# A change to a kernel

A Trainium2 kernel in raw Bass. Each change is traced through the code before it is run; then its result is given, and at the end why.

## The inputs

From the reference program:

~~~python
D_MODEL = 1024
BATCH = 1
SEQ = 1024
DEPTH = 2
N_A_LAYERS = DEPTH // 2
N_B_LAYERS = DEPTH - N_A_LAYERS
MEM_TOKENS = 256
MEM_HEADS = 4
MEM_HEAD_DIM = 64
MEM_WIDTH = MEM_HEADS * MEM_HEAD_DIM
CONV_CH = D_MODEL - MEM_WIDTH
CONV_WIDTH = 31
MIX_WIDTH_A = CONV_CH + MEM_WIDTH
SB_HEADS = 4
SB_HEAD_DIM = 128
SB_WIDTH = SB_HEADS * SB_HEAD_DIM
MIX_WIDTH_B = SB_WIDTH + MEM_WIDTH
Q_BLOCK = 128
N_GROUPS = 4
EXPERTS_PER_GROUP = 4
EXPERT_TOP_K = 2
EXPERT_HIDDEN = D_MODEL // 8
EPS = 1e-6
kernel_name = "yoco_conformer_stickbreak_hmoe"
_drawn_inputs = setup_inputs
def setup_inputs(seed: int = 0) -> dict:
    key = jax.random.key(seed)
    ks = jax.random.split(key, 25)
    f32 = jnp.float32
    def nrm(k, shape, scale):
        return jax.random.normal(k, shape, f32) * scale
    def gain(k, shape):
        return 1.0 + 0.02 * jax.random.normal(k, shape, f32)
    n_a, n_b = N_A_LAYERS, N_B_LAYERS
    return {
        "x": nrm(ks[0], (BATCH, SEQ, D_MODEL), 1.0),
        "mem": nrm(ks[1], (BATCH, MEM_TOKENS, D_MODEL), 1.0),
        "mem_norm_g": gain(ks[2], (D_MODEL,)),
        "mix_norm_g": gain(ks[3], (DEPTH, D_MODEL)),
        "ffn_norm_g": gain(ks[4], (DEPTH, D_MODEL)),
        "w_in_a": nrm(ks[5], (n_a, D_MODEL, 2 * CONV_CH + MEM_WIDTH), D_MODEL ** -0.5),
        "conv_w": nrm(ks[6], (n_a, CONV_WIDTH, CONV_CH), CONV_WIDTH ** -0.5),
        "conv_ln_g": gain(ks[7], (n_a, CONV_CH)),
        "conv_ln_b": nrm(ks[8], (n_a, CONV_CH), 0.02),
        "w_out_a": nrm(ks[9], (n_a, MIX_WIDTH_A, D_MODEL), 0.5 * MIX_WIDTH_A ** -0.5),
        "w_in_b": nrm(ks[10], (n_b, D_MODEL, SB_WIDTH + MEM_WIDTH), D_MODEL ** -0.5),
        "sb_q_norm_g": gain(ks[11], (n_b, SB_HEAD_DIM)),
        "w_out_b": nrm(ks[12], (n_b, MIX_WIDTH_B, D_MODEL), 0.5 * MIX_WIDTH_B ** -0.5),
        "kv_norm_g": gain(ks[13], (D_MODEL,)),
        "w_kv": nrm(ks[14], (D_MODEL, 2 * SB_WIDTH), D_MODEL ** -0.5),
        "sb_k_norm_g": gain(ks[15], (SB_HEAD_DIM,)),
        "w_mem_kv": nrm(ks[16], (DEPTH, D_MODEL, 2 * MEM_WIDTH), D_MODEL ** -0.5),
        "mem_q_norm_g": gain(ks[17], (DEPTH, MEM_HEAD_DIM)),
        "mem_k_norm_g": gain(ks[18], (DEPTH, MEM_HEAD_DIM)),
        "router_g_w": nrm(ks[19], (DEPTH, D_MODEL, N_GROUPS), D_MODEL ** -0.5),
        "router_g_b": nrm(ks[20], (DEPTH, N_GROUPS), 0.01),
        "router_e_w": nrm(ks[21], (DEPTH, N_GROUPS, D_MODEL, EXPERTS_PER_GROUP), D_MODEL ** -0.5),
        "router_e_b": nrm(ks[22], (DEPTH, N_GROUPS, EXPERTS_PER_GROUP), 0.01),
        "moe_w_in": nrm(ks[23], (DEPTH, N_GROUPS, EXPERTS_PER_GROUP, D_MODEL, 2 * EXPERT_HIDDEN), D_MODEL ** -0.5),
        "moe_w_down": nrm(ks[24], (DEPTH, N_GROUPS, EXPERTS_PER_GROUP, EXPERT_HIDDEN, D_MODEL), EXPERT_HIDDEN ** -0.5),
    }
def setup_inputs(seed=0):
    import zlib
    import numpy as np
    out = dict(_drawn_inputs(seed))
    spreads = {}
    factors = {'mem_norm_g': 8.0,
     'mix_norm_g': 2.948,
     'conv_ln_b': 2.67,
     'sb_q_norm_g': 6.098,
     'kv_norm_g': 4.382,
     'sb_k_norm_g': 5.515,
     'mem_q_norm_g': 8.0,
     'mem_k_norm_g': 8.0,
     'router_g_b': 4.481,
     'router_e_b': 3.387}
    for name, (base, spread) in spreads.items():
        noise = np.random.default_rng([zlib.crc32(name.encode()), seed]).standard_normal(out[name].shape)
        drawn = base * np.exp(spread * noise) if base else spread * noise
        out[name] = __import__('jax').numpy.asarray(drawn.astype(out[name].dtype))
    for name, factor in factors.items():
        out[name] = (out[name] * factor).astype(out[name].dtype)
    return out
~~~

## The kernel

This version passes the check below. Parts that the changes do not touch are left out, as marked.

~~~python
from contextlib import ExitStack
import numpy as np
import concourse.bass as bass
from concourse import mybir
F32 = mybir.dt.float32
F32R = mybir.dt.float32r
BF16 = mybir.dt.bfloat16
I32 = mybir.dt.int32
ALU = mybir.AluOpType
ACT = mybir.ActivationFunctionType
AX = mybir.AxisListType.X
P = 128
D = 1024
T = 1024
TT = T // P
KT = D // P
MEM = 256
MT = MEM // P
MH, MHD = 4, 64
MW = MH * MHD
CC = D - MW
# ... lines 22 to 26 left out
SW = SH * SHD
G, EPG, HID = 4, 4, 128
EPS = 1e-6
WC = 256
MTILE = 256
NMT = (T - G) // MTILE + G
NSUB = NMT * MTILE // P
NSTEP = NMT * EPG
BIG = 1.0e30
CHUNKS = [("mem", l, c) for l in range(2) for c in range(2)]
# ... lines 37 to 43 left out
CH = {k: n for n, k in enumerate(CHUNKS)}
RAW = 3
SLOT, PREV = [], []
RSLOT, RPREV = [], []
_last, _turn = {}, 0
for _n, (_kind, _l, _c) in enumerate(CHUNKS):
    _inmoe = _kind in ("in", "dn")
    _turn = (_turn + 1) % (3 if _inmoe else 2)
    SLOT.append(_turn)
    if _turn == 2 and (_kind, _c) in (("in", 0), ("in", 1), ("dn", 0)) and _last.get(2, -1) < CH[("wo", _l, 3)]:
        PREV.append(CH[("wo", _l, 3)])
    else:
        PREV.append(_last.get(_turn, -1))
    _last[_turn] = _n
_last, _turn = {}, 0
for _n, (_kind, _l, _c) in enumerate(CHUNKS):
    _turn = (_turn + 1) % (3 if _kind in ("in", "dn") else 2)
    RSLOT.append(_turn)
    RPREV.append(_last.get(_turn, -1))
# ... lines 63 to 69 stand in the diff
JOBS = []
def _nt(name, tiles, lo):
    return [((name, t, h), lo) for t in range(tiles) for h in range(2)]
def _moe_jobs(l):
    out = [(("x", l, 0, h), True) for h in range(4)]
    for s in range(NSTEP + 1):
        i, e = divmod(s, EPG)
# ... lines 77 to 115 left out
def trunk(nc, a, out):
    ctx = ExitStack()
    with ctx:
        def sb(name, shape, dt=F32, stack=ctx):
            return stack.enter_context(nc.sbuf_tensor(name, shape, dt))
        sems = {}
        def sem(name):
            if name not in sems:
                sems[name] = ctx.enter_context(nc.semaphore(name))
            return sems[name]
# ... lines 126 to 144 left out
        mkT = sb("mkT", [P, 2, 2, 2 * MEM])
# ... lines 146 to 154 left out
        tokid = sb("tokid", [P, TT])
# ... lines 156 to 169 left out
        mx = sb("mx", [P, TT, 4])
# ... lines 171 to 173 left out
        idx = sb("idx", [P, NSUB], I32)
        slot_i = sb("slot_i", [P, TT], I32)
        gates = sb("gates", [P, NSUB, 4])
        grp = sb("grp", [P, 8], I32)
        A = region("region_a", [("hth_a", [P, 6, T], F32R), ("htl_a", [P, 6, T], F32R)],
                   [("xth", [P, 2, KT, MTILE], F32R), ("xtl", [P, 2, KT, MTILE], F32R), ("ath", [P, 2, 2 * P], F32R),
                    ("atl", [P, 2, 2 * P], F32R), ("xg", [P, 2, D], F32)],
                   [("yg", [P, TT, D], F32)])
# ... lines 182 to 184 left out
        C = region("region_c", [("X", [P, TT, D], F32)],
                   [("qmT0", [P, 2, T], F32), ("pb0", [P, 2, D], F32), ("pt0", [P, 2, D], F32), ("on0", [P, 2, MW], F32),
                    ("sg", [P, 2, 512], F32)],
                   [("qT", [P, SH, T], F32), ("qmT1", [P, 2, T], F32), ("hb2", [P, 2048], F32)],
                   [("pad_c", [P, SH, T], F32), ("lt", [P, 3, 512], F32), ("sp", [P, 3, 512], F32)])
        E = region("region_e", [("memb", [P, MT, D], F32), ("mth", [P, KT, MEM], F32R), ("mtl", [P, KT, MEM], F32R),
                    ("cwr", [CW + 2, CC], F32), ("gr", [8, P], F32), ("mkraw", [P, 2, MT, MW], F32)],
# ... lines 192 to 198 stand in the diff
        C["pt1"] = C["hb2"][:, D:2 * D].rearrange("p (o n) -> p o n", o=1)
        PS = ctx.enter_context(nc.psum_tensor("PS", [P, 8, 512], F32))
        def bank(n):
            return PS[:, n, :]
        def banks(n):
            return PS[:, n:n + 2, :].rearrange("p a b -> p (a b)")
# ... lines 205 to 208 left out
        def wraw(n):
            return wraw_[RSLOT[n]] if RSLOT[n] < 2 else E["wraw2"]
        def width(n):
            kind, l, _ = CHUNKS[n]
            return 1024 if kind == "dn" else 6 * WC if (kind, l) == ("wo", 1) else 2048
# ... lines 214 to 217 left out
        def halves(name, t, h):
            tok = slice(t * P, t * P + P)
            if name == "nmem":
                return [(0, 4, E["mth"][:, 4 * h:4 * h + 4, tok], E["mtl"][:, 4 * h:4 * h + 4, tok])]
# ... lines 222 to 229 left out
        v_step, a_step, p_step = sem("v_step"), sem("a_step"), sem("p_step")
# ... lines 231 to 235 left out
        HN_CHUNK = {"hm0": ("qm", 0, 0), "hk0": ("kv", 0, 0), "hk1": ("kv", 0, 1), "hq0": ("qs", 1, 0),
                    "hq1": ("qs", 1, 1), "hm1": ("qm", 1, 0)}
        HB_BEFORE = {"nmix0": ("nmem", MT - 1, 1), "ffn0": ("hm0", 1, 1), "nkv": ("ffn0", TT - 1, 1),
# ... lines 239 to 244 stand in the diff
            return C["hb2"] if name == "hq0" else hb
        def chunk_done(eng, n):
            kind, l, c = CHUNKS[n]
# ... lines 248 to 251 left out
            elif kind == "dn":
# ... lines 253 to 255 left out
        def weight_gain(n):
            kind, l, _ = CHUNKS[n]
            return gkv if kind == "kv" else gmix1 if l == 1 and kind in ("qm", "qs") else None
        def lo_made(eng, n):
            if LO_P[n]:
                eng.wait_ge(w_lo_p, LO_P_CNT[n])
            if LO_P[n] < 2048:
# ... lines 263 to 269 left out
        def _(sp):
            def weight_source(n, g=None):
# ... lines 272 to 274 left out
                if kind == "qm":
                    w, at = (a["w_in_a"], 2 * CC) if l == 0 else (a["w_in_b"], SW)
# ... lines 277 to 321 left out
            def store_y(l, i):
# ... lines 323 to 325 left out
                sp.dma_start(dst, E["ysb"][:, i % 2, :, :]).then_inc(sem(f"y_stored{i % 2}"), 16)
            for t in range(MT):
                sp.dma_start(E["memb"][:, t, :], a["mem"][0, t * P:(t + 1) * P, :]).then_inc(sem("mem_in"), 16)
# ... lines 329 to 356 left out
        def _(pool):
            step = [0]
            def link(ins):
                step[0] += 1
# ... lines 361 to 368 stand in the diff
                    if not w:
                        continue
                    pool.wait_ge(w_hi, m + 1)
                    pool.tensor_tensor(wlo(m)[:, 0:w], wraw(m)[:, 0:w], whi(m)[:, 0:w].bitcast(F32),
                                       ALU.subtract).then_inc(w_lo_p, 1)
# ... lines 374 to 383 left out
            link(pool.affine_select(out=negm[:], in_=negm[:], compare_op=ALU.is_gt, fill=-BIG, base=0,
# ... lines 385 to 394 left out
            pool.tensor_copy(tokid[:], iota_i[:, 0:TT]).then_inc(sem("consts"), 1)
            pool.wait_ge(xp_act, 1)
            for c in range(CT):
                advance(CH["glu", 0, c])
                if PE_TAPS[c]:
# ... lines 400 to 405 left out
                    pool.tensor_tensor(d, ident[:].unsqueeze(1).to_broadcast([P, PE_TAPS[c], P]),
                                       cw[:, c, 0:PE_TAPS[c]].unsqueeze(2).to_broadcast([P, PE_TAPS[c], P]), ALU.mult
                                       ).then_inc(sem("diag_ready"), 1)
            for n in range(CH["wo", 0, 0], CH["in", 0, 0]):
                advance(n)
            def moe(l):
                def gather_x(i, sub):
                    if i >= 1:
                        pool.wait_ge(xp_ready, JOB["x", l, i - 1, 2 * sub + 1] + 1)
                    pool.indirect_dma_start(out=A["xg"][:, sub, :], out_offset=None, in_=hn[l],
                                            in_offset=bass.IndirectOffsetOnAxis(ap=idx[:, 2 * i + sub:2 * i + sub + 1], axis=0)
                                            ).then_inc(sem(f"xg_in{sub}"), 16)
                for i in range(2):
                    pool.wait_ge(sem(f"hn_stored{i}"), 16 * (TT // 2) * (l + 1))
# ... lines 420 to 425 stand in the diff
                    if e == 0 and i + 1 < NMT:
                        gather_x(i + 1, 1)
                    if e == 2 and i + 2 < NMT:
                        gather_x(i + 2, 0)
                    advance(CH["in", l, s])
                    if s >= 1:
                        advance(CH["dn", l, s - 1])
                advance(CH["dn", l, NSTEP - 1])
# ... lines 434 to 440 left out
            for n in range(CH["kv", 0, 0], CH["in", 1, 0]):
                advance(n)
            moe(1)
        @block.scalar
        def _(act):
            step = [0]
            def link(ins):
                step[0] += 1
# ... lines 449 to 456 stand in the diff
                    if PREV[m] >= 0:
                        chunk_done(act, PREV[m])
                    w = width(m)
                    gain = weight_gain(m)
                    if gain is None:
                        act.activation(whi(m)[:, 0:w], wraw(m)[:, 0:w], ACT.Copy).then_inc(w_hi, 1)
                    else:
                        act.wait_ge(sem("small_in"), 16 * 15)
                        for k in range(KT):
                            ws = slice(k * WC, (k + 1) * WC)
                            ins = act.activation(whi(m)[:, ws], wraw(m)[:, ws], ACT.Copy, scale=gain[:, k:k + 1])
                        ins.then_inc(w_hi, 1)
            def raw_count(n):
                return sum(32 if CHUNKS[m][0] == "glu" else 16 for m in range(n + 1) if RSLOT[m] == RSLOT[n])
# ... lines 471 to 474 left out
            def load_router(l):
                act.dma_start(rw[:, :, 0:4], a["router_g_w"][l].rearrange("(p k) g -> p k g", k=KT)).then_inc(sem("router_in"), 16)
# ... lines 477 to 482 left out
            def stats(name, source, tiles, ready):
                for t in range(tiles):
# ... lines 485 to 490 left out
                    act.activation(hb[:, 0:D], source(t), ACT.Square, accum_out=ssqx[:, t:t + 1]).then_inc(sem("sq_ready"), 1)
# ... lines 492 to 505 left out
            def tile_copy(key, dst):
                act.wait_ge(pj_ready, TILE[key] + 1)
                b = 2 + TILE[key] % 4
                act.activation(dst, PS[:, b, 0:WC], ACT.Copy).then_inc(pj_a, 1)
            def heads_out(name, gain, dst):
                for pr in range(2):
                    for h in range(2):
                        key = (name, pr, h)
                        act.wait_ge(xp_ready, JOB[key] + 1)
                        act.activation(dst(pr, h), bank(JOB[key] % 2), ACT.Copy, scale=gcol[:, gain:gain + 1]
                                       ).then_inc(xp_act, 1)
            def memory_attention(l):
                pb, pt, nb = C[f"pb{l}"], C[f"pt{l}"], 2 - l
                k0 = 6 if l == 0 else 4
                for t in range(TT + 1):
                    if t < TT:
                        act.wait_ge(sem("s_max"), l * TT + t + 1)
                        if t >= nb:
                            act.wait_ge(xp_ready, JOB["p", l, t - nb, 1] + 1)
                        if (l, t) == (0, 1):
# ... lines 526 to 532 stand in the diff
                            key = ("p", l, t, h)
                            if t >= nb and h == 0:
                                act.wait_ge(sem("pv_ready"), l * TT + t - nb + 1)
                            out_hi(key, [(pt[:, t % nb, h * 512:(h + 1) * 512], bank(JOB[key] % 2))])
                    if t >= 1:
                        key = ("o", l, t - 1)
                        v = bank(JOB[key] % 2)[:, 0:2 * P].rearrange("p (k t) -> p k t", k=2)
# ... lines 540 to 542 left out
            def logits_out(l, h):
                act.wait_ge(sem("lg_ready"), l * TT + 4 * h + 4)
                act.activation(logits_half(h), PS[0:20, 2 + h, :], ACT.Copy).then_inc(sem("lg_out"), 1)
            def router_and_dispatch(l):
                for t in range(TT):
                    act.wait_ge(h_ready, NT_BASE[f"ffn{l}"] + t + 1)
                    act.dma_start(hn[l][t * P:(t + 1) * P, :], hb[:, (t % 2) * D:(t % 2) * D + D]
                                  ).then_inc(sem(f"hn_stored{t % 2}"), 16)
                    for h in range(2):
# ... lines 552 to 554 left out
                        out_hi(key, [(E["rT"][:, t % 2, 4 * h:4 * h + 4, :], half_view(key))])
                    if t == 5:
                        logits_out(l, 0)
# ... lines 558 to 569 stand in the diff
                    i, e = divmod(s, EPG)
                    if s < NSTEP and i + 1 < NMT:
                        x_out(l, i + 1, e)
                    if s >= 1:
                        key = ("act", l, s - 1)
                        out_hi(key, [(A["ath"][:, (s - 1) % 2, :], bank(JOB[key] % 2)[:, 0:2 * P])])
                        if s % EPG == 1 and s > EPG:
                            y_out(l, s // EPG - 1)
                    if s < NSTEP:
                        advance(CH["in", l, s])
                        for sub in range(2):
# ... lines 581 to 583 left out
                            act.activation(E["sgm"][:, s % 2, sub, :], PS[:, 6 + sub, 0:HID],
                                           ACT.Silu).then_inc(sem("silu_ready"), 1)
                    if s >= 1:
                        advance(CH["dn", l, s - 1])
# ... lines 588 to 592 left out
            def y_out(l, i):
                act.wait_ge(sem("down_ready"), l * NSTEP + EPG * (i + 1))
                if i >= 2 or l:
                    wait_stored(l, i)
                act.activation(E["ysb"][:, i % 2, 0, :], banks(2), ACT.Copy).then_inc(sem("y_out_a"), 1)
# ... lines 598 to 604 left out
            act.dma_start(E["cwr"][0:CW, :], a["conv_w"][0]).then_inc(sem("small_in"), 16)
            act.dma_start(E["cwr"][CW:CW + 1, :], a["conv_ln_g"]).then_inc(sem("small_in"), 16)
            act.dma_start(E["cwr"][CW + 1:CW + 2, :], a["conv_ln_b"]).then_inc(sem("small_in"), 16)
# ... lines 608 to 613 left out
            act.dma_start(gkv[:], a["kv_norm_g"].rearrange("(p k) -> p k", k=KT)).then_inc(sem("small_in"), 16)
            act.dma_start(gmix1[:], a["mix_norm_g"][1].rearrange("(p k) -> p k", k=KT)).then_inc(sem("small_in"), 16)
            load_router(0)
            stats("nmem", lambda t: E["memb"][:, t, :], MT, lambda t: act.wait_ge(sem("mem_in"), 16 * MT))
            act.wait_ge(xp_ready, JOB[("cw",)] + 1)
            act.activation(cw[:].rearrange("p c w -> p (c w)"), PS[:, 0, 0:CT * (CW + 2)], ACT.Copy)
            act.activation(gcol[:, 0:6], PS[:, 0, 256:262], ACT.Copy).then_inc(xp_act, 1)
# ... lines 621 to 640 left out
            for c in range(CT):
# ... lines 642 to 644 left out
                        tile_copy(("qm", 0, 0, t), hb[:, t * WC:(t + 1) * WC])
                advance(CH["glu", 0, c])
                for h in range(2):
# ... lines 648 to 651 left out
                    act.activation(C["sg"][:, s % 2, :], bank(3 + 2 * (s % 2)), ACT.Sigmoid).then_inc(sem("sig_ready"), 1)
# ... lines 653 to 658 left out
            for c in range(CT):
# ... lines 660 to 662 left out
                act.activation(C["pb0"][:, c % 2, :], E["cv"][:, c, :], ACT.Square).then_inc(sem("xsq_ready"), 1)
            act.wait_ge(sem("var_used"), CT)
            link(act.activation(C["pt0"][:, 0, :], banks(2), ACT.Ln, scale=1.0 / CC, bias=eps_t[:]))
            act.activation(C["pt0"][:, 1, :], C["pt0"][:, 0, :], ACT.Exp, scale=-0.5).then_inc(sem("std_ready"), 1)
# ... lines 667 to 689 left out
                        tile_copy(("kv", 0, c, t), hb[:, t * WC:(t + 1) * WC] if c < 2 else
                                  E["V"][:, t, j * WC:(j + 1) * WC])
# ... lines 692 to 713 left out
            for head in range(SH):
                for i in range(NSB + 1):
# ... lines 716 to 725 left out
                    if i >= 1:
# ... lines 727 to 731 left out
                        act.activation(B["wgt"][:, m % 2, 0:w], PS[:, m % ZB, 0:w], ACT.Exp).then_inc(sem("wgt_ready"), 1)
# ... lines 733 to 735 left out
            for c in range(4):
                advance(CH["wo", 1, c])
            ffn(1)
        @block.vector
        def _(dve):
            step = [0]
            def link(ins):
                step[0] += 1
# ... lines 744 to 751 stand in the diff
                        continue
                    dve.wait_ge(w_hi, m + 1)
                    gain = weight_gain(m)
                    if gain is not None:
                        dve.wait_ge(sem("small_in"), 16 * 15)
                        for k in range(KT):
                            ws = slice(k * WC, (k + 1) * WC)
                            ins = dve.scalar_tensor_tensor(out=wlo(m)[:, ws], in0=wraw(m)[:, ws], scalar=gain[:, k:k + 1],
                                                           in1=whi(m)[:, ws].bitcast(F32), op0=ALU.mult, op1=ALU.subtract)
                        ins.then_inc(w_lo_v, 1)
                        continue
                    w = slice(LO_P[m], width(m))
                    dve.tensor_tensor(wlo(m)[:, w], wraw(m)[:, w], whi(m)[:, w].bitcast(F32),
                                      ALU.subtract).then_inc(w_lo_v, 1)
            def rsqrt(to, squares, n, count):
                x, y, t = nx[:, 0:n], ny[:, 0:n], nt_[:, 0:n]
                link(dve.tensor_scalar(x, squares[:, 0:n], 1.0 / count, EPS, ALU.mult, ALU.add))
# ... lines 769 to 782 left out
            def norm(name, source, tiles, lo=True, gain=True):
# ... lines 784 to 789 left out
                def h_tile(t):
# ... lines 791 to 795 left out
                    if gain:
                        dve.scalar_tensor_tensor(out=h, in0=source(t), scalar=rsx[:, t:t + 1], in1=gb[:], op0=ALU.mult,
                                                 op1=ALU.mult).then_inc(h_ready, 1)
                    else:
                        dve.tensor_scalar(h, source(t), rsx[:, t:t + 1], None, ALU.mult).then_inc(h_ready, 1)
# ... lines 801 to 807 left out
            def head_norm(name):
                kind, l, c = HN_CHUNK[name]
                nh, hd = (MH, MHD) if kind == "qm" else (2, SHD)
                tile_out(dve, (kind, l, c, TT - 1))
                v = raw_heads(name)[:].rearrange("p (a d) -> p a d", d=hd)
                for i in range(TT * nh):
                    ins = dve.tensor_tensor_reduce(out=junk[:, (i * hd) % 256:(i * hd) % 256 + hd], in0=v[:, i, :], in1=v[:, i, :],
                                                   scale=1.0, scalar=0.0, op0=ALU.mult, op1=ALU.add, accum_out=ssq[:, i:i + 1])
# ... lines 816 to 818 left out
                dve.tensor_tensor(v, v, rs[:, 0:TT * nh].unsqueeze(2).to_broadcast([P, TT * nh, hd]), ALU.mult
                                  ).then_inc(sem("hn_ready"), 1)
            def attention_steps(l):
# ... lines 822 to 828 stand in the diff
                    link(dve.reciprocal(pri[:, t, :], psm[:, t, :]))
                    dve.wait_ge(sem("pv_ready"), l * TT + t + 1)
                    if t >= 2:
                        dve.wait_ge(xp_ready, JOB["o", l, t - 2] + 1)
                    dve.tensor_tensor(on[:, t % 2, :].rearrange("p (h d) -> p h d", h=MH),
                                      PS[:, 4 + t % 2, 0:MW].rearrange("p (h d) -> p h d", h=MH),
                                      pri[:, t, :].unsqueeze(2).to_broadcast([P, MH, MHD]), ALU.mult
                                      ).then_inc(sem("on_ready"), 1)
                def lows(t):
                    key = ("o", l, t)
                    v = bank(JOB[key] % 2)[:, 0:2 * P].rearrange("p (k t) -> p k t", k=2)
# ... lines 840 to 851 left out
            def dispatch(l):
                rt = E["rt"]
# ... lines 854 to 858 left out
                lg = rt[:, 0, 0:160].rearrange("p (t c) -> p t c", t=TT)
# ... lines 860 to 862 left out
                dg = rt[:, 1, 0:32].rearrange("p (t g) -> p t g", g=4)
                gmax, m1, m2, mm = (rt[:, 3, 8 * k:8 * k + 8] for k in range(4))
                oh = rt[:, 4, 0:32].rearrange("p (t g) -> p t g", g=4)
                o1 = rt[:, 4, 32:64].rearrange("p (t g) -> p t g", g=4)
                o2 = rt[:, 4, 64:96].rearrange("p (t g) -> p t g", g=4)
                pr = rt[:, 4, 96:128].rearrange("p (t g) -> p t g", g=4)
                sel = rt[:, 5, 0:32].rearrange("p (t g) -> p t g", g=4)
                sel2 = rt[:, 5, 32:64].rearrange("p (t g) -> p t g", g=4)
                eg = rt[:, 5, 64:96].rearrange("p (t g) -> p t g", g=4)
                eg2 = rt[:, 5, 96:128].rearrange("p (t g) -> p t g", g=4)
                gg = rt[:, 3, 32:40]
                w1, w2, pm = rt[:, 3, 40:48], rt[:, 3, 48:56], rt[:, 3, 56:64]
                def over(v, n=4):
                    return v.unsqueeze(2).to_broadcast([P, TT, n])
                def first_max(values, top, onehot):
                    link(dve.tensor_reduce(top, values, AX, ALU.max))
                    link(dve.tensor_tensor(pr, values, over(top), ALU.is_equal))
                    link(dve.tensor_tensor(pr, pr, desc[:].unsqueeze(1).to_broadcast([P, TT, 4]), ALU.mult))
                    link(dve.tensor_reduce(pm, pr, AX, ALU.max))
                    link(dve.tensor_tensor(onehot, pr, over(pm), ALU.is_equal))
# ... lines 883 to 906 stand in the diff
                pre = pc[:, 0:32].rearrange("p (t g) -> p t g", g=4)
                cnt = pc[:, 32:64].rearrange("p (t g) -> p t g", g=4)
                tb = rt[:, 6, 96:132].rearrange("p (t g) -> p t g", g=4)
                link(dve.memset(tb[:, 0, :], 0.0))
                for t in range(TT):
                    link(dve.tensor_tensor(tb[:, t + 1, :], tb[:, t, :], cnt[:, t, :], ALU.add))
                total, nt, base = tb[:, TT, :], rt[:, 6, 132:136], rt[:, 6, 136:140]
                end = rt[:, 6, 140:144]
                link(dve.tensor_scalar(nt, total, 0.0, None, ALU.is_gt))
                for m in range(1, T // MTILE):
                    link(dve.scalar_tensor_tensor(out=nt, in0=total, scalar=float(m * MTILE), in1=nt,
                                                  op0=ALU.is_gt, op1=ALU.add))
                link(dve.tensor_copy(end, nt))
                for g in range(1, G):
                    link(dve.tensor_tensor(end[:, g:g + 1], end[:, g - 1:g], nt[:, g:g + 1], ALU.add))
                link(dve.tensor_tensor(base, end, nt, ALU.subtract))
                link(dve.tensor_scalar(base, base, float(MTILE), None, ALU.mult))
                cmp = rt[:, 7, 0:28].rearrange("p (i g) -> p i g", g=4)
                link(dve.tensor_tensor(cmp, end.unsqueeze(1).to_broadcast([P, NMT, 4]),
                                       iota[:, 0:NMT].unsqueeze(2).to_broadcast([P, NMT, 4]), ALU.is_le))
                gi = rt[:, 7, 28:28 + NMT]
                link(dve.tensor_reduce(gi, cmp, AX, ALU.add))
                dve.tensor_scalar(grp[:, 0:NMT], gi, float(G - 1), None, ALU.min).then_inc(sem("grp_ready"), 1)
                link(dve.tensor_tensor(pre, pre, tb[:, 0:TT, :], ALU.add))
                link(dve.tensor_tensor(pre, pre, base.unsqueeze(1).to_broadcast([P, TT, 4]), ALU.add))
                link(dve.tensor_tensor(pre, pre, oh, ALU.mult))
                link(dve.tensor_reduce(mm, pre, AX, ALU.add))
                link(dve.tensor_copy(slot_i[:], mm))
                sa, sb_ = rt[:, 7, 40:48], rt[:, 7, 48:56]
                saf, sbf = rt[:, 7, 56:64], rt[:, 7, 64:72]
                link(dve.tensor_single_scalar(sa.bitcast(I32), slot_i[:], 7, ALU.arith_shift_right))
# ... lines 938 to 957 stand in the diff
                    sub, half = divmod(h, 2)
                    at_ = (slice(None), i % 2, slice(4 * half, 4 * half + 4), slice(sub * P, (sub + 1) * P))
                    out_lo(key, [(A["xtl"][at_], half_view(key), A["xth"][at_])])
                def y_out(i):
                    dve.wait_ge(sem("down_ready"), l * NSTEP + EPG * (i + 1))
# ... lines 963 to 971 stand in the diff
                        x_low(i + 1, e)
                    if s >= 1:
                        key = ("act", l, s - 1)
                        out_lo(key, [(A["atl"][:, (s - 1) % 2, :], bank(JOB[key] % 2)[:, 0:2 * P], A["ath"][:, (s - 1) % 2, :])])
                        if s % EPG == 1 and s > EPG:
                            y_out(s // EPG - 1)
                    if s < NSTEP:
                        advance(CH["in", l, s])
                        for sub in range(2):
# ... lines 981 to 983 left out
                            u = PS[:, 6 + sub, HID:2 * HID]
                            dve.scalar_tensor_tensor(out=E["actm"][:, s % 2, sub, :], in0=E["sgm"][:, s % 2, sub, :],
                                                     scalar=gates[:, 2 * i + sub, e:e + 1], in1=u, op0=ALU.mult,
                                                     op1=ALU.mult).then_inc(sem("act_ready"), 1)
# ... lines 988 to 990 left out
                for t in range(TT):
                    dve.wait_ge(sem(f"yg_in{t}"), 16 * (l + 1))
                    dve.tensor_tensor(X[:, t, :], X[:, t, :], A["yg"][:, t, :], ALU.add).then_inc(sem("x_sum"), 1)
            def residual(l):
                for c in range(4):
                    advance(CH["wo", l, c])
                    for t in range(TT):
# ... lines 998 to 1002 left out
                        dve.tensor_tensor(xs, xs, PS[:, 2 + TILE[key] % 4, 0:WC], ALU.add).then_inc(pj_v, 1)
# ... lines 1004 to 1006 left out
            dve.tensor_scalar(gcol[:, 4:5], gcol[:, 4:5], float(SHD) ** -0.5, None, ALU.mult).then_inc(sem("gcol_ready"), 1)
# ... lines 1008 to 1024 left out
            def glu(c, h):
                s = 2 * c + h
                dve.wait_ge(sem("sig_ready"), s + 1)
                dve.tensor_tensor(cin[:, c % 2, CW - 1 + h * 512:CW - 1 + (h + 1) * 512], bank(2 + 2 * (s % 2)),
                                  C["sg"][:, s % 2, :], ALU.mult).then_inc(sem("cin_ready"), 1)
# ... lines 1030 to 1032 left out
            for c in range(CT):
                dve.wait_ge(sem("cin_ready"), 2 * c + 2)
                for j in range(PE_TAPS[c], CW):
# ... lines 1036 to 1038 left out
                    elif j == PE_TAPS[c]:
                        dve.wait_ge(sem("base_ready"), c)
                        dve.scalar_tensor_tensor(out=cv[:, c, :], in0=src, scalar=tap, in1=banks(6), op0=ALU.mult,
                                                 op1=ALU.add).then_inc(sem("base_used"), 1)
# ... lines 1043 to 1062 left out
            for c in range(CT):
                dve.scalar_tensor_tensor(out=cv[:, c, :], in0=banks(6), scalar=-1.0 / CC, in1=cv[:, c, :], op0=ALU.mult,
                                         op1=ALU.add).then_inc(sem("xc_ready"), 1)
            dve.wait_ge(sem("std_ready"), 1)
            for c in range(CT + 1):
                if c < CT:
                    dve.tensor_tensor(cv[:, c, :], cv[:, c, :], C["pt0"][:, 1, :], ALU.mult).then_inc(sem("y0_ready"), 1)
                if c >= 1:
                    dve.wait_ge(sem("ln_hi"), c)
                    dve.tensor_tensor(A["htl_a"][:, c - 1, :], C["pb0"][:, (c - 1) % 2, :], A["hth_a"][:, c - 1, :].bitcast(F32),
                                      ALU.subtract).then_inc(sem("ln_lo"), 1)
# ... lines 1074 to 1092 left out
            def head_lo(head):
                for h in range(2):
                    dve.wait_ge(sem("sbo_hi"), 2 * head + h + 1)
                    q = slice(h * 512, (h + 1) * 512)
                    dve.tensor_tensor(A["htl_a"][:, head, q], bank(4 + 2 * (head % 2) + h), A["hth_a"][:, head, q].bitcast(F32),
                                      ALU.subtract).then_inc(sem("sbo_lo"), 1)
            for head in range(SH):
                for i, (b, q0, w, diag) in enumerate(SB_STEPS):
# ... lines 1101 to 1105 left out
                    dve.scalar_tensor_tensor(out=s, in0=PS[:, n % ZB, 0:w], scalar=0.0, in1=C["lt"][:, n % 3, 0:w],
                                             op0=ALU.max, op1=ALU.add).then_inc(sem("sp_ready"), 1)
# ... lines 1108 to 1127 left out
        def _(pe):
# ... lines 1129 to 1164 left out
            def head_jobs(name):
# ... lines 1166 to 1168 left out
                for pr in range(2):
                    for h in range(2):
                        b = job((name, pr, h))
                        for q in range(4):
                            t = 4 * h + q
                            ins = pe.transpose(PS[:, b, q * P:(q + 1) * P], raw[:, t * WC + pr * P:t * WC + (pr + 1) * P], ident[:])
                        ins.then_inc(xp_ready, 1)
            def channel_sums(c):
# ... lines 1177 to 1179 left out
                for h in range(2):
                    ins = pe.matmul(bank(6 + h), ones[:], E["cv"][:, c, h * 512:(h + 1) * 512], start=c == 0, stop=c == CT - 1)
                if c == CT - 1:
                    ins.then_inc(sem("mean_ready"), 1)
            def memory_attention(l, after_first=None):
# ... lines 1185 to 1194 stand in the diff
                    if t >= 2:
                        pe.wait_ge(sem("on_ready"), l * TT + t - 1)
                    for h in range(MH):
                        for m in range(MT):
                            q = h * MT + m
                            ins = pe.matmul(PS[:, 4 + t % 2, h * MHD:(h + 1) * MHD], pt[:, t % nb, q * P:(q + 1) * P],
                                            mv[:, l, m, h * MHD:(h + 1) * MHD], start=m == 0, stop=m == MT - 1)
                    ins.then_inc(sem("pv_ready"), 1)
                def out_job(t):
                    pe.wait_ge(sem("on_ready"), l * TT + t + 1)
                    b = job(("o", l, t))
                    for q in range(2):
                        ins = pe.transpose(PS[:, b, q * P:(q + 1) * P], on[:, t % 2, q * P:(q + 1) * P], ident[:])
# ... lines 1208 to 1211 left out
                else:
                    tile_out(pe, ("qs", 1, 1, TT - 1))
                scores(0)
# ... lines 1215 to 1223 stand in the diff
                            ins = pe.transpose(PS[:, b, q * P:(q + 1) * P], pb[:, t % nb, (4 * h + q) * P:(4 * h + q + 1) * P],
                                               ident[:])
                        ins.then_inc(xp_ready, 1)
# ... lines 1227 to 1232 left out
            def router(l):
                def logits(t):
# ... lines 1235 to 1238 left out
                    for k in range(KT):
                        ins = pe.matmul(PS[0:20, 2 + t // 4, t % 4 * P:(t % 4 + 1) * P], rw[:, k, :], E["rT"][:, t % 2, k, :],
                                        start=k == 0, stop=k == KT - 1)
# ... lines 1242 to 1244 left out
                for t in range(TT):
                    pe.wait_ge(sem("lg_out"), 2 * l + t // 4 + 1)
                    ins = pe.transpose(PS[:, 5, t * 20:(t + 1) * 20], logits_half(t // 4)[:, t % 4 * P:(t % 4 + 1) * P],
                                       ident[0:20, 0:20])
                ins.then_inc(sem("lt_ready"), 1)
                pe.wait_ge(sem("oh_ready"), l + 1)
# ... lines 1251 to 1260 stand in the diff
                    sub, half = divmod(h, 2)
                    if half == 0:
                        pe.wait_ge(sem(f"xg_in{sub}"), 16 * (l * NMT + i + 1))
                    b = job(("x", l, i, h))
                    for k in range(4):
# ... lines 1266 to 1271 stand in the diff
                    if s % EPG == 0:
                        last = JOB["x", l, i, 3]
# ... lines 1274 to 1276 left out
                    for sub in range(2):
                        if s >= 1:
                            pe.wait_ge(sem("act_ready"), 2 * (l * NSTEP + s - 1) + sub + 1)
                        o = PS[:, 6 + sub, 0:WC]
                        for k in range(KT):
# ... lines 1282 to 1286 left out
                            ins = pe.matmul(o, xl, whi(n)[:, ws], start=False, stop=k == KT - 1)
# ... lines 1288 to 1294 left out
                def down(s):
                    i, e = divmod(s, EPG)
                    n = CH["dn", l, s]
# ... lines 1298 to 1303 left out
                    for sub in range(2):
                        ah = A["ath"][:, s % 2, sub * P:(sub + 1) * P]
                        al = A["atl"][:, s % 2, sub * P:(sub + 1) * P]
                        for h in range(2):
                            o = bank(2 + 2 * sub + h)
# ... lines 1309 to 1311 left out
                            ins = pe.matmul(o, al, whi(n)[:, ws], start=False, stop=e == EPG - 1)
                    ins.then_inc(sem("down_ready"), 1)
# ... lines 1314 to 1319 stand in the diff
                        x_job(i + 1, e)
                    if s >= 1:
# ... lines 1322 to 1328 left out
            for c in range(CT):
                pe.transpose(PS[:, 0, c * (CW + 2):(c + 1) * (CW + 2)], E["cwr"][:, c * P:(c + 1) * P], ident[0:CW + 2, 0:CW + 2])
            pe.transpose(PS[:, 0, 256:262], gr[0:6, :], ident[0:6, 0:6]).then_inc(xp_ready, 1)
# ... lines 1332 to 1369 left out
                    tile_out(pe, ("qm", 0, 0, TT - 1))
# ... lines 1371 to 1392 left out
            pe.wait_ge(sem("p_ready"), TT)
# ... lines 1394 to 1494 left out
~~~

## The check

Each version is built for the chip and then run in the instruction-level simulator with its race detector on. The run must end, and the outputs must be finite and agree with the reference within bounds. A version can fail by a data race, a semaphore race, a deadlock, NaN or inf, wrong values, a read of memory that it has not written, or a refusal by the build. The simulator fills memory that was never written with NaN and refuses most reads of bytes that still belong to an earlier tile.

## Change 1, to the kernel above

~~~diff
--- before.py
+++ after.py
@@ -63,7 +63,7 @@
     if _turn == 2 and _last.get(2, -1) < CH[("in", _l, 0)]:
         RPREV[-1] = -1
     _last[_turn] = _n
-LO_P = [0 if k in ("dn", "kv", "qs") or (k, l) == ("qm", 1) or (k, c) in (("in", 0), ("in", 1)) else 768 if k == "in" else 2048
+LO_P = [0 if k in ("dn", "kv", "qs") or (k, l) == ("qm", 1) else (768 if c else 1024) if k == "in" else 2048
         for k, l, c in CHUNKS]
 LO_P_CNT = [sum(x > 0 for x in LO_P[:n + 1]) for n in range(len(CHUNKS))]
 LO_V_CNT = [sum(x < 2048 for x in LO_P[:n + 1]) for n in range(len(CHUNKS))]
@@ -192,7 +192,7 @@
                    [("cin", [P, 2, T + CW - 1], F32), ("cv", [P, CT, T], F32)],
                    [("kT", [P, SH, T], F32), ("V", [P, TT, SW], F32)],
                    [("sgm", [P, 2, 2, P], F32), ("actm", [P, 2, 2, P], F32), ("rt", [P, 8, 160], F32),
-                    ("rT", [P, 2, KT, P], F32), ("boh", [P, TT, P], F32), ("av", [P, TT, NSUB, 5], F32)],
+                    ("rT", [P, 2, KT, P], F32), ("boh", [P, TT, P], F32), ("av", [P, TT, NSUB, 4], F32), ("avi", [P, TT, NSUB], F32), ("aoh", [P, TT, NSUB], F32)],
                    [("pad_e", [P, 1024], F32), ("ysb", [P, 2, 2, D], F32), ("pad_e2", [P, 832], F32), ("wraw2", [P, 2048], F32)])
         X, gr = C["X"], E["gr"]
         C["pb1"] = C["hb2"][:, 0:D].rearrange("p (o n) -> p o n", o=1)
@@ -239,6 +239,8 @@
                      "ffn1": ("hq1", 1, 1)}
         def diagonals(c):
             return C["pb0"][:, c % 2, 0:PE_TAPS[c] * P].rearrange("p (j n) -> p j n", j=PE_TAPS[c])
+        def score_banks(l, t):
+            return 6 if l == 1 and t % 2 else 2
         def logits_half(h):
             return E["actm" if h else "sgm"][0:20].rearrange("p a b n -> p (a b n)")
         def raw_heads(name):
@@ -361,8 +363,8 @@
                 ins.then_inc(p_step, 1)
                 pool.wait_ge(p_step, step[0])
             at = [0]
-            def advance(n):
-                while at[0] < len(CHUNKS) and at[0] <= n + 2 and PREV[at[0]] <= n - 1:
+            def advance(n, ahead=2):
+                while at[0] < len(CHUNKS) and at[0] <= n + ahead and PREV[at[0]] <= n - 1:
                     m = at[0]
                     at[0] += 1
                     w = min(LO_P[m], width(m))
@@ -420,6 +422,7 @@
                 pool.wait_ge(sem("idx_ready"), l + 1)
                 gather_x(0, 0)
                 gather_x(0, 1)
+                advance(CH["in", l, 0], 0)
                 gather_x(1, 0)
                 for s in range(NSTEP):
                     i, e = divmod(s, EPG)
@@ -449,8 +452,8 @@
                 ins.then_inc(a_step, 1)
                 act.wait_ge(a_step, step[0])
             at = [0]
-            def advance(n):
-                while at[0] < len(CHUNKS) and at[0] <= n + 2 and PREV[at[0]] <= n - 1:
+            def advance(n, ahead=2):
+                while at[0] < len(CHUNKS) and at[0] <= n + ahead and PREV[at[0]] <= n - 1:
                     m = at[0]
                     at[0] += 1
                     act.wait_ge(w_raw[RSLOT[m]], raw_count(m))
@@ -526,7 +529,7 @@
                             act.wait_ge(sem("base_ready"), CT - 1)
                         for h in range(MH):
                             ins = act.activation(pb[:, t % nb, h * MEM:(h + 1) * MEM],
-                                                 banks(2)[:, h * MEM:(h + 1) * MEM], ACT.Exp,
+                                                 banks(score_banks(l, t))[:, h * MEM:(h + 1) * MEM], ACT.Exp,
                                                  bias=nmx[:, t, h:h + 1], accum_out=psm[:, t, h:h + 1])
                         ins.then_inc(sem("p_ready"), 1)
                         for h in range(2):
@@ -558,12 +561,12 @@
                 logits_out(l, 1)
                 act.wait_ge(sem("dg_ready"), l + 1)
                 act.activation(E["rt"][:, 1, 0:32], E["rt"][:, 1, 0:32], ACT.Exp).then_inc(sem("eg_ready"), 1)
+                advance(CH["in", l, 0], 0)
                 act.wait_ge(sem("dm_ready"), l + 1)
                 act.activation(E["rt"][:, 2, 0:8], E["rt"][:, 2, 0:8], ACT.Exp).then_inc(sem("em_ready"), 1)
                 if l == 0:
                     load_router(1)
             def moe(l):
-                advance(CH["in", l, 0])
                 for h in range(4):
                     x_out(l, 0, h)
                 for s in range(NSTEP + 1):
@@ -744,8 +747,8 @@
                 ins.then_inc(v_step, 1)
                 dve.wait_ge(v_step, step[0])
             at = [0]
-            def advance(n):
-                while at[0] < len(CHUNKS) and at[0] <= n + 2 and PREV[at[0]] <= n - 1:
+            def advance(n, ahead=2):
+                while at[0] < len(CHUNKS) and at[0] <= n + ahead and PREV[at[0]] <= n - 1:
                     m = at[0]
                     at[0] += 1
                     if LO_P[m] >= 2048:
@@ -822,7 +825,7 @@
                 on = C["on0"] if l == 0 else B["on1"]
                 def maxima(t):
                     dve.wait_ge(sem("s_ready"), l * TT + t + 1)
-                    link(dve.tensor_reduce(mx[:, t, :], banks(2).rearrange("p (h m) -> p h m", h=MH), AX, ALU.max))
+                    link(dve.tensor_reduce(mx[:, t, :], banks(score_banks(l, t)).rearrange("p (h m) -> p h m", h=MH), AX, ALU.max))
                     dve.tensor_scalar(nmx[:, t, :], mx[:, t, :], -1.0, None, ALU.mult).then_inc(sem("s_max"), 1)
                 def outputs(t):
                     dve.wait_ge(sem("p_ready"), l * TT + t + 1)
@@ -883,24 +886,6 @@
                 first_max(glog, gmax, oh)
                 dve.tensor_tensor(dg, glog, over(gmax), ALU.subtract).then_inc(sem("dg_ready"), 1)
                 dve.tensor_copy(rt[:, 6, 0:32].rearrange("p (t g) -> p t g", g=4), oh).then_inc(sem("oh_ready"), 1)
-                se = rt[:, 7, 0:128].rearrange("p (t g e) -> p t g e", t=TT, g=4)
-                link(dve.tensor_tensor(se, lg[:, :, 4:20].rearrange("p t (g e) -> p t g e", g=4),
-                                       oh.unsqueeze(3).to_broadcast([P, TT, 4, 4]), ALU.mult))
-                link(dve.tensor_reduce(sel, se.rearrange("p t g e -> p t e g"), AX, ALU.add))
-                first_max(sel, m1, o1)
-                link(dve.scalar_tensor_tensor(out=sel2, in0=o1, scalar=-BIG, in1=sel, op0=ALU.mult, op1=ALU.add))
-                first_max(sel2, m2, o2)
-                dve.tensor_tensor(rt[:, 2, 0:8], m2, m1, ALU.subtract).then_inc(sem("dm_ready"), 1)
-                dve.wait_ge(sem("eg_ready"), l + 1)
-                link(dve.tensor_reduce(gg, dg, AX, ALU.add))
-                dve.wait_ge(sem("em_ready"), l + 1)
-                link(dve.tensor_scalar(mm, rt[:, 2, 0:8], 1.0, None, ALU.add))
-                link(dve.tensor_tensor(mm, mm, gg, ALU.mult))
-                link(dve.reciprocal(w1, mm))
-                link(dve.tensor_tensor(w2, w1, rt[:, 2, 0:8], ALU.mult))
-                link(dve.tensor_tensor(eg, o1, over(w1), ALU.mult))
-                link(dve.tensor_tensor(eg2, o2, over(w2), ALU.mult))
-                link(dve.tensor_tensor(eg, eg, eg2, ALU.add))
                 dve.wait_ge(sem("cnt_ready"), l + 1)
                 pc = rt[:, 6, 32:96]
                 link(dve.tensor_copy(pc, PS[:, 3, 0:64]))
@@ -938,20 +923,37 @@
                 link(dve.tensor_single_scalar(sb_.bitcast(I32), slot_i[:], P - 1, ALU.bitwise_and))
                 link(dve.tensor_copy(saf, sa.bitcast(I32)))
                 link(dve.tensor_copy(sbf, sb_.bitcast(I32)))
-                vals = rt[:, 2, 16:56].rearrange("p (t v) -> p t v", v=5)
-                link(dve.tensor_copy(vals[:, :, 0], tokid[:]))
-                link(dve.tensor_copy(vals[:, :, 1:5], eg))
-                aoh = rt[:, 0, 0:TT * NSUB].rearrange("p (t a) -> p t a", t=TT)
+                aoh = E["aoh"][:]
                 link(dve.tensor_tensor(aoh, over(saf, NSUB), iota[:, 0:NSUB].unsqueeze(1).to_broadcast([P, TT, NSUB]),
                                        ALU.is_equal))
                 for t in range(TT):
                     dve.tensor_scalar(E["boh"][:, t, :], iota[:], sbf[:, t:t + 1], None, ALU.is_equal)
-                dve.tensor_tensor(E["av"][:], aoh.unsqueeze(3).to_broadcast([P, TT, NSUB, 5]),
-                                  vals.unsqueeze(2).to_broadcast([P, TT, NSUB, 5]), ALU.mult).then_inc(sem("av_in"), 1)
+                dve.tensor_tensor(E["avi"][:], aoh, over(tokid[:], NSUB), ALU.mult).then_inc(sem("avi_in"), 1)
                 dve.wait_ge(sem("slots_ready"), l + 1)
-                v = PS[:, 4, 0:NSUB * 5].rearrange("p (a v) -> p a v", v=5)
-                link(dve.tensor_copy(gates[:], v[:, :, 1:5]))
-                dve.tensor_copy(idx[:], v[:, :, 0]).then_inc(sem("idx_ready"), 1)
+                dve.tensor_copy(idx[:], PS[:, 4, 0:NSUB]).then_inc(sem("idx_ready"), 1)
+                se = rt[:, 7, 0:128].rearrange("p (t g e) -> p t g e", t=TT, g=4)
+                link(dve.tensor_tensor(se, lg[:, :, 4:20].rearrange("p t (g e) -> p t g e", g=4),
+                                       oh.unsqueeze(3).to_broadcast([P, TT, 4, 4]), ALU.mult))
+                link(dve.tensor_reduce(sel, se.rearrange("p t g e -> p t e g"), AX, ALU.add))
+                first_max(sel, m1, o1)
+                link(dve.scalar_tensor_tensor(out=sel2, in0=o1, scalar=-BIG, in1=sel, op0=ALU.mult, op1=ALU.add))
+                first_max(sel2, m2, o2)
+                dve.tensor_tensor(rt[:, 2, 0:8], m2, m1, ALU.subtract).then_inc(sem("dm_ready"), 1)
+                dve.wait_ge(sem("eg_ready"), l + 1)
+                link(dve.tensor_reduce(gg, dg, AX, ALU.add))
+                dve.wait_ge(sem("em_ready"), l + 1)
+                link(dve.tensor_scalar(mm, rt[:, 2, 0:8], 1.0, None, ALU.add))
+                link(dve.tensor_tensor(mm, mm, gg, ALU.mult))
+                link(dve.reciprocal(w1, mm))
+                link(dve.tensor_tensor(w2, w1, rt[:, 2, 0:8], ALU.mult))
+                link(dve.tensor_tensor(eg, o1, over(w1), ALU.mult))
+                link(dve.tensor_tensor(eg2, o2, over(w2), ALU.mult))
+                link(dve.tensor_tensor(eg, eg, eg2, ALU.add))
+                dve.tensor_tensor(E["av"][:], aoh.unsqueeze(3).to_broadcast([P, TT, NSUB, 4]),
+                                  eg.unsqueeze(2).to_broadcast([P, TT, NSUB, 4]), ALU.mult).then_inc(sem("av_in"), 1)
+            def take_gates(l):
+                dve.wait_ge(sem("gates_ready"), l + 1)
+                link(dve.tensor_copy(gates[:], PS[:, 3, 0:NSUB * 4].rearrange("p (a v) -> p a v", v=4)))
             def moe(l):
                 def x_low(i, h):
                     key = ("x", l, i, h)
@@ -963,9 +965,10 @@
                     if i >= 2:
                         dve.wait_ge(sem(f"y_stored{i % 2}"), 16 * (l * ((NMT + 1 - i % 2) // 2) + i // 2))
                     dve.tensor_copy(E["ysb"][:, i % 2, 1, :], banks(4)).then_inc(sem("y_out_v"), 1)
-                advance(CH["in", l, 0])
+                advance(CH["in", l, 0], 0)
                 for h in range(4):
                     x_low(0, h)
+                take_gates(l)
                 for s in range(NSTEP + 1):
                     i, e = divmod(s, EPG)
                     if s < NSTEP and i + 1 < NMT:
@@ -1185,10 +1188,10 @@
                 qmT, pb, pt, nb = C[f"qmT{l}"], C[f"pb{l}"], C[f"pt{l}"], 2 - l
                 on = C["on0"] if l == 0 else B["on1"]
                 def scores(t):
-                    if t >= 1:
-                        pe.wait_ge(sem("p_ready"), l * TT + t)
+                    if t >= 1 + l:
+                        pe.wait_ge(sem("p_ready"), l * TT + t - l)
                     for pr in range(2):
-                        ins = pe.matmul(bank(2 + pr), qmT[:, pr, t * P:(t + 1) * P], mkT[:, l, pr, :], start=True, stop=True)
+                        ins = pe.matmul(bank(score_banks(l, t) + pr), qmT[:, pr, t * P:(t + 1) * P], mkT[:, l, pr, :], start=True, stop=True)
                     ins.then_inc(sem("s_ready"), 1)
                 def outputs(t):
                     pe.wait_ge(xp_act, JOB["p", l, t, 1] + 1)
@@ -1215,9 +1218,9 @@
                 if after_first:
                     after_first()
                 for t in range(TT):
-                    pe.wait_ge(sem("p_ready"), l * TT + t + 1)
                     if t + 1 < TT:
                         scores(t + 1)
+                    pe.wait_ge(sem("p_ready"), l * TT + t + 1)
                     for h in range(2):
                         b = job(("p", l, t, h))
                         for q in range(4):
@@ -1251,10 +1254,9 @@
                 oh = E["rt"][:, 6, 0:32]
                 pe.matmul(PS[:, 3, 0:32], lstrict[:], oh, start=True, stop=True)
                 pe.matmul(PS[:, 3, 32:64], ones[:], oh, start=True, stop=True).then_inc(sem("cnt_ready"), 1)
-                pe.wait_ge(sem("av_in"), l + 1)
+                pe.wait_ge(sem("avi_in"), l + 1)
                 for t in range(TT):
-                    ins = pe.matmul(PS[:, 4, 0:NSUB * 5], E["boh"][:, t, :], E["av"][:, t].rearrange("p a v -> p (a v)"),
-                                    start=t == 0, stop=t == TT - 1)
+                    ins = pe.matmul(PS[:, 4, 0:NSUB], E["boh"][:, t, :], E["avi"][:, t, :], start=t == 0, stop=t == TT - 1)
                 ins.then_inc(sem("slots_ready"), 1)
             def moe(l):
                 def x_job(i, h):
@@ -1266,6 +1268,12 @@
                         at_ = 4 * half + k
                         ins = pe.transpose(PS[:, b, k * P:(k + 1) * P], A["xg"][:, sub, at_:at_ + KT * (P - 1) + 1:KT], ident[:])
                     ins.then_inc(xp_ready, 1)
+                def slot_gates():
+                    pe.wait_ge(sem("av_in"), l + 1)
+                    for t in range(TT):
+                        ins = pe.matmul(PS[:, 3, 0:NSUB * EPG], E["boh"][:, t, :], E["av"][:, t].rearrange("p a v -> p (a v)"),
+                                        start=t == 0, stop=t == TT - 1)
+                    ins.then_inc(sem("gates_ready"), 1)
                 def hidden(s):
                     i = s // EPG
                     n = CH["in", l, s]
@@ -1314,6 +1322,8 @@
                 pe.wait_ge(sem("idx_ready"), l + 1)
                 for h in range(4):
                     x_job(0, h)
+                    if h == 1:
+                        slot_gates()
                 for s in range(NSTEP + 1):
                     i, e = divmod(s, EPG)
                     if s < NSTEP and i + 1 < NMT:
~~~

### Trace

1. Hunks in order.
 - `LO_P`: "in" chunks 0 and 1 go from 0 to 1024 and 768 Pool columns.
 - Region E, fourth variant: `av` shrinks from 5 to 4 values, and `avi` and `aoh` (each [P, TT, NSUB]) are appended.
 - `score_banks`: layer 1 odd t uses banks 6, 7.
 - Pool, Scalar and Vector `advance` gain `ahead`.
 - Pool: `advance(CH["in", l, 0], 0)` goes between gathers.
 - Scalar: exp source bank; the advance moves from `moe` to after `eg_ready`.
 - Vector: the maxima bank; in `dispatch` the expert-selection block moves after `idx_ready`; new `avi_in`; `take_gates`.
 - PE: score waits, slots matmul on `avi`, new `slot_gates` into bank 3 with `gates_ready`.

2. `LO_P`. Pool waits `w_hi >= m + 1`, then writes `wlo(m)[:, 0:w]`; Vector takes `slice(LO_P[m], width(m))`. For in chunk 0 that is 0:1024 and 1024:2048, for the others 0:768 and 768:2048. Disjoint and complete. `LO_P_CNT` and `LO_V_CNT` are derived from the same list, so the counts follow. Pool's overwrite of the previous chunk's lows is ordered because Scalar runs `chunk_done(act, PREV[m])` before the `w_hi` increment. Closed.

3. Does Pool's new advance starve something? Pool waits `w_hi` for in chunk 0, which Scalar issues right after `eg_ready`, needing `dg_ready`, the chunk's `w_raw` and `chunk_done` of `PREV[m]`. Vector's `dg_ready` comes early in dispatch. `gather_x(1, 0)` follows, and PE's `x_job(1, 0)` waits for it. No cycle appears here.

4. Score banks. Layer 1, t=0 uses banks 2, 3; t=1 uses 6, 7; t=2 returns to 2, 3 after `p_ready >= 8 + 1`, meaning the exp of t=0 is complete. That exp itself needed `s_max`, so the maxima read is over. t=7 waits for 8 + 6, the exp of t=5 on banks 6, 7. In layer 0 `scores(t + 1)` waits `p_ready >= t + 1`, the same value as the line that moved below it. Earlier users of banks 6, 7 before layer 1 lie partly in left-out lines. Nothing printed shows a conflict.

5. Region E by bytes per partition. NMT = 1020 // 256 + 4 = 7, so NSUB = 14 and TT = 8.
 - Fourth variant: `sgm` 2048, `actm` 2048, `rt` 8 × 160 × 4 = 5120, `rT` 8192, `boh` 4096. Sum 21504.
 - Before: `av` 8 × 14 × 5 × 4 = 2240, end 23744.
 - After: `av` 8 × 14 × 4 × 4 = 1792, end 23296; `avi` 448, end 23744; `aoh` 448, end 24192.
 - Fifth variant: `pad_e` 4096, `ysb` 2 × 2 × 1024 × 4 = 16384 (end 20480), `pad_e2` 832 × 4 = 3328 (end 23808), `wraw2` 8192, at 23808 to 32000.
 
 The old variant stopped 64 bytes short of `wraw2`. Now `aoh` covers 23744 to 24192 and shares bytes 23808 to 24192, 384 per partition, with `wraw2`: its columns 0 to 95. The `region` helper is left out, but pads called `pad_e` and `pad_e2` make sense only if the variants are laid from one common base.

6. Are the two live together? `wraw(n)` is `E["wraw2"]` when `RSLOT[n]` is 2, which occurs only for "in" and "dn" chunks. For the first such chunk of a layer, `RPREV[-1] = -1`, so no earlier chunk gates its load. `pad_e2` was sized so that this raw buffer starts just past `av`, which fits a load in flight during dispatch. SP's exact wait is in the left-out lines 277 to 321.

7. Which chunk is first? At the first "in" the turn becomes (previous + 1) % 3, with previous 0 or 1. If 1, in chunk 0 is in `wraw2`; if 0, in chunk 0 is in slot 1 and in chunk 1 is in `wraw2`. The printed kinds before layer 0's experts are "mem" (4), "qm" (1), "glu" (CT = 768 / 128 = 6) and "wo" (4). If those are all, 15 chunks precede, the last has turn 15 % 2 = 1, and in chunk 0 takes `wraw2`.

8. Accesses in that case. Vector writes `link(dve.tensor_tensor(aoh, ...ALU.is_equal))` ahead of `idx_ready`, and reads `aoh` for `avi` and again, after `em_ready`, for `av`. Scalar, after `eg_ready`, runs `advance(CH["in", l, 0], 0)`: it waits for `w_raw` and copies `wraw(m)[:, 0:2048]` to `whi`, including columns 0 to 95. Then it waits for `dm_ready` and only afterwards gives `em_ready`. So the DMA into `wraw2` must be complete before `em_ready`, hence before the last read of `aoh`. A hidden SP wait on `av_in` would therefore be a deadlock, not an order.

9. Does anything order the write of `aoh` against that DMA or the Scalar copy? Scalar's copy needs `dg_ready`, which precedes the `aoh` write by many Vector steps, with `cnt_ready` between. Vector waits for nothing from the weight stream between `dg_ready` and `aoh`. Pool also reads `wraw` columns 0 to 1023 after `idx_ready`, without knowing about the later `aoh` read. Engines are independent and only semaphores order them, as the Trainium skill's architecture page states. So DMA write against Vector write or read, and Vector write against Scalar read, are unordered. If in chunk 1 holds the slot instead, its load is still not made to wait for `av_in` by any printed line.

10. Remaining places. `se` lands in `rt[:, 7, 0:128]` over `saf` and `sbf`, after `slots_ready`; their readers precede `avi_in`. `lg` in `rt[:, 0]` survives since `aoh` moved out. Bank 3: `slot_gates` follows `av_in`, and Vector copied `pc` before that; `down(0)` writes bank 3 only after `act_ready`, which Vector gives after `take_gates`. PE's wait on `av_in` between x jobs 1 and 2 needs `em_ready`, which Scalar gives before `moe`. No cycle.

11. Weighing: the moved dispatch, gates and score banks close on printed waits. The appended `aoh` runs 384 bytes into the raw weight buffer, which is filled and read during dispatch. The forecast is a data race; the same overlap would also corrupt weights or the one-hot, but the detector should meet the unordered access first. The residual doubt is the hidden SP wait.

Verdict before the run: it fails with a data race (chance of passing: 7 in 100).

### Result

The version failed with a data race.

~~~text
RaceCondition: Single-core race (core 0)
WRITE(aoh) without proper synchronization with prior op WRITE(wraw2) that updates w_raw2 to 16, but this WRITE only waited on w_raw2 >= 0. The prior op is SDMA packets on HWDGE queue of SP (qSPDynamicHW) engines 0,1,2,3,4,5,6,7,8,9,10,11,12,13,14,15 (#39 on engine 0).
Prior Instruction I-119 :  SP DMACopy out=[dt.float32@wraw2_set:[[2048, 128], [1, 2048]], R64[SP_bcreg0_lo:SP_bcreg0_hi]] in=[dt.float32@in_moe_w_in_set:R[SP_tmp_117][[2048, 128], [1, 2048]], R64[SP_bcreg0_lo:SP_bcreg0_hi]] queue=qSPDynamicHW mode=Copy oob_is_err=True cce_op=AluOpType.bypass single_packet=False ant_dge_precooked=True  update:S[w_raw2]+=16
Current Instruction I-4736 : DVE TensorTensor wait:S[v_step]>=288 out=[dt.float32@aoh_set:[[112, 128], [1, 112]]] in=[dt.float32@rt_set+1176:[[1280, 128], [1, 8], [0, 14]], dt.float32@iota_set:[[128, 128], [0, 8], [1, 14]]] op=AluOpType.is_equal  update:S[v_step]++1
~~~

## Trying a fix

Steps 5 and 9 found this fault: `aoh`, bytes 23744 to 24192, runs 384 bytes into `wraw2`. I-4736 writes it with `w_raw2 >= 0`; I-119 raises that count to 16. 96 more `pad_e2` columns separate them; a wait on `av_in` would deadlock, as step 8 found.

~~~diff
--- before.py
+++ after.py
@@ -194,5 +194,5 @@
                    [("sgm", [P, 2, 2, P], F32), ("actm", [P, 2, 2, P], F32), ("rt", [P, 8, 160], F32),
                     ("rT", [P, 2, KT, P], F32), ("boh", [P, TT, P], F32), ("av", [P, TT, NSUB, 4], F32), ("avi", [P, TT, NSUB], F32), ("aoh", [P, TT, NSUB], F32)],
-                   [("pad_e", [P, 1024], F32), ("ysb", [P, 2, 2, D], F32), ("pad_e2", [P, 832], F32), ("wraw2", [P, 2048], F32)])
+                    [("pad_e", [P, 1024], F32), ("ysb", [P, 2, 2, D], F32), ("pad_e2", [P, 928], F32), ("wraw2", [P, 2048], F32)])
         X, gr = C["X"], E["gr"]
         C["pb1"] = C["hb2"][:, 0:D].rearrange("p (o n) -> p o n", o=1)
~~~

`wraw2` now starts at 24192, exactly where `aoh` ends, and stops at 32384. The `cin` and `cv` variant already takes 33008 bytes, so the region should not grow. The 384 bytes gained at the top lie in the last `cv` channel and `V` tile, which `wraw2` already touched, so hidden waits likely still cover them. What remains is a second fault in the moved dispatch or the score banks; step 10 and the printed waits speak against one. Chance of passing: 85 in 100.

The patched version passed the check.

The patch cures the fault: `wraw2` starts where `aoh` ends, and no part of the change or overlap is given up. The run confirms the patched version as a whole, not on a chip; no hunk was tested alone. "would deadlock" holds only where in chunk 0 takes `wraw2`, which step 7 left open. The forecast's "hidden waits likely still cover them" guessed at left-out lines. Its list of what the 384 bytes meet leaves out `mkraw` in the first variant, which ends at 32256; the old `wraw2` touched `mkraw` too. No other printed place needs mending.

## Why change 1 failed

The deciding rule, that unordered writes to the same bytes race, is in the message; the Trainium skill's architecture page likewise says engines synchronize only through semaphores and calls unsynced concurrent access a real hazard. Before the change the fourth variant ended at 23744, below `wraw2`, so distance protected these lines. On a chip (not run) the load and the one-hot could overwrite each other.

The trace in hindsight. The forecast was right. Step 5 decided it: its byte sums hold on recounting, and the message, together with the patched version, which only moves `wraw2`, bears out that the variants share one base, which the trace had inferred because `region` is left out. Step 9 named the reported pair, DMA write against Vector write.

Step 7 rested on left-out chunk kinds with "If those are all", and step 8 argued for that case alone. Steps 6 and 11 left open a hidden SP wait. The result settles that no wait ordered this load and the `aoh` write; it does not say which chunk the load brings. The bank and gate findings of steps 4 and 10 agree with the patched version passing, which leaves those lines as they are.

To carry over. When buffers are appended to one variant of a shared memory region, add up its new end in bytes and compare it with the start of any buffer in another variant that may be written or read while the first is live, paddings included.
